# A change to a kernel

A Trainium2 kernel in Tile. Each change is traced through the code before it is run; then its result is given, and at the end why.

## The inputs

From the reference program:

~~~python
D_MODEL = 2048
BATCH = 1
SEQ = 256
DEPTH = 1
HG_HEADS = 16
HG_KDIM = 128
HG_VDIM = 128
HG_WIDTH = HG_HEADS * HG_KDIM
HG_CHUNK = 64
ATTN_GROUPS = ((128, 1), (512, 4), (2048, 16))
ATTN_HEADS_PER_GROUP = 4
HEAD_DIM = 128
ATTN_WIDTH = len(ATTN_GROUPS) * ATTN_HEADS_PER_GROUP * HEAD_DIM
ATTN_OUT = ATTN_HEADS_PER_GROUP * HEAD_DIM
ROPE_THETA = 10000.0
D_FF = 5632
CONV_WIDTH = 3
NORM_EPS = 1e-6
NEG_INF = -1e30
IN_COLS = 4 * HG_WIDTH + 3 * ATTN_WIDTH + 2 * D_MODEL
MIX_WIDTH = D_MODEL
LRU_WIDTH = MIX_WIDTH // 2
GMLP_WIDTH = MIX_WIDTH - LRU_WIDTH
IN_WIDTH = 2 * LRU_WIDTH + 2 * GMLP_WIDTH
LRU_HEADS = 8
LRU_HEAD_DIM = LRU_WIDTH // LRU_HEADS
CONV_WIDTH_2 = 4
CONV_LEFT = 2
LRU_C = 8.0
GMLP_HEADS = 8
GMLP_HEAD_DIM = GMLP_WIDTH // GMLP_HEADS
CHUNK = 128
PEER_HEADS = 8
PEER_KEYS = 128
PEER_EXPERTS = PEER_KEYS * PEER_KEYS
PEER_TOPK = 16
PEER_QDIM = 256
PEER_HALF = PEER_QDIM // 2
PEER_BLOCK = 128
EPS = 1e-6
_drawn_inputs = setup_inputs
def setup_inputs(seed=0):
    out = dict(first_inputs(seed))
    for name, value in second_inputs(seed + 1).items():
        if name != "x":
            out[name + "_2"] = value
    return out
def setup_inputs(seed=0):
    import zlib
    import numpy as np
    out = dict(_drawn_inputs(seed))
    spreads = {}
    factors = {'hg_norm_g': 3.499,
     'conv_b': 2.867,
     'lru_b_a_2': 33.788,
     'lru_b_x_2': 20.991,
     'gmlp_ln_g_2': 13.557,
     'gmlp_ln_b_2': 14.663,
     'final_norm_g_2': 7.974,
     'norm2_g': 2.683,
     'ffn_norm_g_2': 3.425}
    for name, (base, spread) in spreads.items():
        noise = np.random.default_rng([zlib.crc32(name.encode()), seed]).standard_normal(out[name].shape)
        drawn = base * np.exp(spread * noise) if base else spread * noise
        out[name] = __import__('jax').numpy.asarray(drawn.astype(out[name].dtype))
    for name, factor in factors.items():
        out[name] = (out[name] * factor).astype(out[name].dtype)
    return out
~~~

## The kernel

This version passes the check below. Parts that the changes do not touch are left out, as marked.

~~~python
import numpy as np
from contextlib import ExitStack
import concourse.bass as bass
import concourse.tile as tile
from concourse import mybir
F32 = mybir.dt.float32
F32R = mybir.dt.float32r
U32 = mybir.dt.uint32
AF = mybir.ActivationFunctionType
ALU = mybir.AluOpType
AX = mybir.AxisListType
PSUM = bass.MemoryType.PSUM
DRAM = bass.MemoryType.DRAM
T = 256
D = 2048
EPS = 1e-6
NEG = -1e30
DFF = 5632
NPAIR = DFF // 128
LEVELS = (64, 32, 16, 8, 4, 2, 1)
DILS = (1, 4, 16)
SCALE = 128 ** -0.5
VECS = [
# ... lines 24 to 27 left out
VOFF = {}
# ... lines 29 to 32 left out
NVEC = _o
def wstat(w):
    k, m = w.shape
    return np.ascontiguousarray(w.reshape(k // 128, 128, m // 128, 128).transpose(2, 1, 0, 3))
def wmov(w, n):
    k, m = w.shape
    return np.ascontiguousarray(w.reshape(k // 128, 128, m // n, n).transpose(2, 1, 0, 3))
# ... lines 40 to 86 left out
    tt = np.arange(T)[:, None]
    ss = np.arange(T)[None, :]
# ... lines 89 to 101 left out
class Build:
    def __init__(self, tc, I, out, taps=None):
        self.tc, self.nc, self.I, self.out = tc, tc.nc, I, out
        self.taps = taps or {}
        with ExitStack() as ctx:
            self.ctx = ctx
            self.run()
    def tap(self, name, ap):
        if name in self.taps:
            self.nc.sync.dma_start(self.taps[name], ap)
    def pool(self, name, bufs=1, side=None, space=None, ctx=None):
        kw = {}
        if side:
            kw["side"] = side
        if space is not None:
            kw["space"] = space
        else:
            kw["reuse_waits"] = "tile"
        return (ctx or self.ctx).enter_context(self.tc.tile_pool(name=name, bufs=bufs, **kw))
    def wload(self, src, shape):
# ... lines 122 to 125 left out
        raw = self.wp.tile([128, 1024], F32, name="raw", tag="raw", bufs=self.NRAW)
        pat = {2: "p (a b) -> p a b", 3: "p (a b c) -> p a b c"}[len(shape)]
        kw = dict(zip("abc", shape))
        rv = raw[:, :n].rearrange(pat, **kw)
        nc.sync.dma_start(rv, src)
        hi = self.wp.tile([128, 1024], F32R, name="whi", tag="whi", bufs=self.NHI)
        lo = self.wp.tile([128, 1024], F32R, name="wlo", tag="wlo", bufs=self.NLO)
        nc.scalar.copy(hi[:, :n], raw[:, :n])
        nc.vector.tensor_sub(lo[:, :n], raw[:, :n], hi[:, :n].bitcast(F32))
        return hi[:, :n].rearrange(pat, **kw), lo[:, :n].rearrange(pat, **kw)
    def mm(self, ps, pairs):
        n = len(pairs)
        for i, (a, b) in enumerate(pairs):
            self.nc.tensor.matmul(ps, a, b, start=(i == 0), stop=(i == n - 1))
    def proj(self, wsrc, X, kts, koff=0):
        ps = self.psmm()
        xh, xl = X
        n = len(kts)
        for k0 in range(0, n, 8):
            kk = kts[k0:k0 + 8]
            hi, lo = self.wload(wsrc[:, kk[0]:kk[-1] + 1, :], (len(kk), 128))
            for i, k in enumerate(kk):
                s, e = (k0 + i == 0), (k0 + i == n - 1)
                self.nc.tensor.matmul(ps[:, :T], hi[:, i], xh[:, k - koff], start=s, stop=False)
                self.nc.tensor.matmul(ps[:, :T], hi[:, i], xl[:, k - koff], start=False, stop=False)
                self.nc.tensor.matmul(ps[:, :T], lo[:, i], xh[:, k - koff], start=False, stop=e)
        return ps[:, :T]
    def projt(self, wsrc, X, n):
# ... lines 154 to 156 left out
        for k0 in range(0, 16, per):
            hi, lo = self.wload(wsrc[:, k0:k0 + per, :], (per, n))
            for i in range(per):
                k = k0 + i
                for tt, ps in enumerate((p0, p1)):
                    c = slice(tt * 128, tt * 128 + 128)
                    self.nc.tensor.matmul(ps[:, :n], xh[:, k, c], hi[:, i], start=(k == 0), stop=False)
                    self.nc.tensor.matmul(ps[:, :n], xh[:, k, c], lo[:, i], start=False, stop=False)
                    self.nc.tensor.matmul(ps[:, :n], xl[:, k, c], hi[:, i], start=False, stop=(k == 15))
        return p0[:, :n], p1[:, :n]
    def psmm(self):
        return self.ps.tile([128, 512], F32, name="mm", tag="mm", bufs=3)
    def psa(self):
        return self.ps.tile([128, 512], F32, name="pa", tag="pa", bufs=2)
    def psb(self):
        return self.ps.tile([128, 512], F32, name="pb", tag="pb", bufs=2)
    def pss(self):
        return self.ps.tile([128, 512], F32, name="pz", tag="pz", bufs=1)
    def colsum(self, ss):
        ps = self.pss()
        for tt in range(2):
            self.nc.tensor.matmul(ps[:, 2 * tt:2 * tt + 2], ss[:, tt * 128:tt * 128 + 128], self.ones2,
                                  start=True, stop=True)
        col = self.sm.tile([128, 2], F32, name="col", tag="col", bufs=4)
        self.nc.vector.tensor_copy(col, ps[:, 0:4:2])
        return col
    def pow_mh(self, out, x):
        n = x.shape[1]
        self.nc.gpsimd.tensor_tensor(out, x, self.mhalf[:, :n], op=ALU.pow)
    def rcol(self, col, n):
        t = self.sm.tile([128, 2], F32, name="rc0", tag="col", bufs=4)
        self.nc.vector.tensor_scalar(t, col, 1.0 / n, EPS, op0=ALU.mult, op1=ALU.add)
        r = self.sm.tile([128, 2], F32, name="rc", tag="rc", bufs=3)
        self.pow_mh(r, t)
        return r
    def bcast(self, col, name):
        ps = self.pss()
        for tt in range(2):
            self.nc.tensor.matmul(ps[:, tt * 128:tt * 128 + 128],
                                  col[:, tt:tt + 1].to_broadcast([128, 128]), self.ident,
                                  start=True, stop=True)
        b = self.sm.tile([128, T], F32, name=name, tag="rb", bufs=3)
        self.nc.scalar.copy(b, ps[:, :T])
        return b
    def vec(self, name, i=None, n=1):
        o, w = VOFF[name]
        if i is None:
            return self.pv[:, o:o + w]
        return self.pv[:, o + i:o + i + n]
    def split_tile(self):
        h = self.sp.tile([128, 16, T], F32R, name="sph", tag="sph")
        l = self.sp.tile([128, 16, T], F32R, name="spl", tag="spl")
        return h, l
    def split(self, X, k, src, scale=None):
        h, l = X
        if scale is None:
            self.nc.scalar.copy(h[:, k], src)
            self.nc.vector.tensor_sub(l[:, k], src, h[:, k].bitcast(F32))
        else:
            self.nc.scalar.activation(h[:, k], src, AF.Copy, scale=scale)
            self.nc.vector.scalar_tensor_tensor(l[:, k], src, scale, h[:, k].bitcast(F32),
                                                op0=ALU.mult, op1=ALU.subtract)
    def run(self):
        nc, tc = self.nc, self.tc
        self.NRAW, self.NHI, self.NLO = 5, 3, 3
        self.cp = self.pool("const")
        self.sm = self.pool("small")
        self.wp = self.pool("weights")
        self.sp = self.pool("splits", bufs=2)
        self.ps = self.pool("psum", bufs=1, space=PSUM)
        self.dr = self.pool("dram", bufs=1, space=DRAM)
        I = self.I
        self.pv = self.cp.tile([128, NVEC], F32, name="pvec")
        nc.sync.dma_start(self.pv, I["pvec"])
        self.ident = self.cp.tile([128, 128], F32, name="ident")
        self.ones2 = self.cp.tile([128, 2], F32, name="ones2")
        nc.vector.memset(self.ones2, 1.0)
        self.mhalf = self.cp.tile([128, 8], F32, name="mhalf")
        nc.vector.memset(self.mhalf, -0.5)
        self.mixer()
        self.ffn()
        self.second()
        self.peer()
    def mixer(self):
        nc, I = self.nc, self.I
        ctx = ExitStack()
        X = self.split_tile()
        O = self.split_tile()
        hgctx = ExitStack()
        at = self.pool("attn", side="right", ctx=ctx)
        hg = self.pool("hgrn", ctx=hgctx)
        self.hg = hg
        ss = self.sm.tile([128, T], F32, name="ss", tag="ss", bufs=2)
        for c in range(8):
            x = hg.tile([128, 2, T], F32, name="xin", tag="D", bufs=2)
            nc.sync.dma_start(x, I["xT"][:, 2 * c:2 * c + 2])
            sq = hg.tile([128, 2, T], F32, name="xsq", tag="M", bufs=2)
            nc.scalar.activation(sq, x, AF.Square)
            for j in range(2):
                k = 2 * c + j
                self.split(X, k, x[:, j], self.vec("norm1_g", k))
                if k == 0:
                    nc.gpsimd.tensor_copy(ss, sq[:, 0])
                else:
                    nc.gpsimd.tensor_add(ss, ss, sq[:, j])
            if c == 0:
                nc.sync.dma_start(self.ident, I["ident"])
        R = self.rcol(self.colsum(ss), D)
        Rb = self.bcast(R, "R1")
        p0 = self.vec("hg_lb_param", 0, 16)
        p1 = self.vec("hg_lb_param", 16, 16)
        pm = self.cp.tile([128, 8, 16], F32, name="lbtmp")
        nc.vector.tensor_max(pm[:, 0], p0, p1)
# ... lines 270 to 272 left out
        nc.vector.tensor_add(pm[:, 5], pm[:, 3], pm[:, 4])
        nc.vector.reciprocal(pm[:, 6], pm[:, 5])
        nc.vector.tensor_mul(pm[:, 7], pm[:, 4], pm[:, 6])
        lbc = self.cp.tile([128, 4, 16], F32, name="lbc")
# ... lines 277 to 282 left out
        hgn = self.cp.tile([128, 1], F32, name="hgn")
        nc.vector.tensor_scalar(hgn, self.vec("hg_norm_g"), 0.5, None, op0=ALU.mult)
        self.hgn = hgn
        lmask = hg.tile([128, 7, 128], F32, name="lmask")
        nc.sync.dma_start(lmask, I["lmask"])
        rmask = hg.tile([128, T], F32, name="rmask")
# ... lines 289 to 293 left out
        YB = self.attention(at, X, R, Rb)
        gt = self.pool("gates", ctx=ctx)
        ga = gt.tile([128, 16, T], F32, name="ga")
        gb = gt.tile([128, 16, T], F32, name="gb")
        for src, g in (("w_ga", ga), ("w_gb", gb)):
# ... lines 299 to 303 left out
        M = self.split_tile()
        for ob in range(16):
            pa = self.proj(I["w_pa"][ob], O, list(range(16)))
            pb = self.proj(I["w_pb"][ob], YB, list(range(4)))
            t = gt.tile([128, 2, T], F32, name="mixt", tag="mixt", bufs=2)
            nc.vector.scalar_tensor_tensor(t[:, 0], ga[:, ob], 1.0, pa, op0=ALU.add, op1=ALU.mult)
            nc.vector.scalar_tensor_tensor(t[:, 1], gb[:, ob], 1.0, pb, op0=ALU.add, op1=ALU.mult)
            nc.vector.tensor_add(t[:, 0], t[:, 0], t[:, 1])
            self.split(M, ob, t[:, 0])
        ctx.close()
        self.hp = self.pool("h")
        self.h = self.hp.tile([128, 16, T], F32, name="h")
        for c in range(2):
            nc.sync.dma_start(self.h[:, 8 * c:8 * c + 8], I["xT"][:, 8 * c:8 * c + 8])
        self.H1 = self.split_tile()
        ss = self.sm.tile([128, T], F32, name="ss1", tag="ss", bufs=2)
        for ob in range(16):
            ps = self.proj(I["w_out"][ob], M, list(range(16)))
            hk = self.h[:, ob]
            nc.vector.scalar_tensor_tensor(hk, ps, 0.5, hk, op0=ALU.mult, op1=ALU.add)
            self.split(self.H1, ob, hk, self.vec("norm2_g", ob))
            self.sumsq(ss, hk, ob)
        self.tap("h1", self.h)
        self.ss1 = ss
    def sumsq(self, ss, src, k, scale=1.0):
        sq = self.sm.tile([128, T], F32, name="sq", tag="sq", bufs=2)
        if k == 0:
            self.nc.scalar.activation(ss, src, AF.Square, scale=scale)
        else:
            self.nc.scalar.activation(sq, src, AF.Square, scale=scale)
            self.nc.gpsimd.tensor_add(ss, ss, sq)
    def hgrn_pair(self, p, X, O, R, Rb):
        nc, I, hg = self.nc, self.I, self.hg
        kts = list(range(16))
        def evac(src, tag, bufs):
            z = hg.tile([128, 2, T], F32, name=tag, tag=tag, bufs=bufs)
            for j in range(2):
                ps = self.proj(I[src][2 * p + j], X, kts)
                nc.vector.tensor_mul(z[:, j], ps, Rb)
            return z
        def tanh(z):
            t = hg.tile([128, 2, T], F32, name="th", tag="th", bufs=1)
            nc.scalar.activation(t, z, AF.Tanh, scale=0.5)
            return t
        q = evac("w_hq", "zq", 2)
        t = tanh(q)
        nc.vector.scalar_tensor_tensor(q, t, 1.0, q, op0=ALU.add, op1=ALU.mult)
        g = evac("w_hg", "zg", 2)
        t = tanh(g)
        nc.vector.scalar_tensor_tensor(g, t, 1.0, g, op0=ALU.add, op1=ALU.mult)
        v = hg.tile([128, 2, 2, 128], F32, name="hv", tag="hv", bufs=2)
        for tt, ps in enumerate(self.projt(I["w_hi"][p], X, 256)):
# ... lines 356 to 358 left out
        k = hg.tile([128, 2, T], F32, name="hk", tag="hk", bufs=2)
        G = hg.tile([128, 2, T], F32, name="hG", tag="hG", bufs=1)
# ... lines 361 to 367 left out
        A = hg.tile([128, 2, 2, 128], F32, name="hA", tag="hA", bufs=1)
        A01 = hg.tile([128, 2, 128], F32, name="hA01", tag="hA01", bufs=1)
        ps = self.psa()
        pv = ps.rearrange("p (j b t) -> p j b t", j=2, b=2)
# ... lines 372 to 377 left out
        E = hg.tile([128, 2, T], F32, name="hD", tag="D", bufs=2)
        M = hg.tile([128, 2, T], F32, name="hM", tag="M", bufs=2)
# ... lines 380 to 385 left out
        ps = self.psa()
# ... lines 387 to 389 left out
        for li, b in enumerate(LEVELS):
            E = hg.tile([128, 2, T], F32, name="hD", tag="D", bufs=2)
            M = hg.tile([128, 2, T], F32, name="hM", tag="M", bufs=2)
# ... lines 393 to 417 left out
        o = hg.tile([128, 4, 128], F32, name="ho", tag="ho", bufs=1)
        sq = hg.tile([128, 4, 128], F32, name="hsq", tag="hsq", bufs=1)
        oss = self.sm.tile([128, 3, 4], F32, name="oss", tag="oss", bufs=2)
# ... lines 421 to 430 left out
        of = hg.tile([128, 2, T], F32, name="hof", tag="hsq", bufs=1)
# ... lines 432 to 438 left out
    def attention(self, at, X, R, Rb):
        nc, I = self.nc, self.I
        cosR = at.tile([128, T], F32, name="cosR")
        sinR = at.tile([128, T], F32, name="sinR")
# ... lines 443 to 446 left out
        am0 = at.tile([128, 3, 128], F32, name="am0")
        am1 = at.tile([128, 3, 256], F32, name="am1")
        nc.sync.dma_start(am0, I["am0"])
        nc.sync.dma_start(am1, I["am1"])
        V = at.tile([128, 2, 1536], F32, name="av")
# ... lines 452 to 454 left out
        ybh = at.tile([128, 4, T], F32R, name="ybh")
        ybl = at.tile([128, 4, T], F32R, name="ybl")
        for hs in range(4):
            S0 = at.tile([128, 3, 128], F32, name="S0", tag="S0", bufs=2)
            S1 = at.tile([128, 3, 256], F32, name="S1", tag="S1", bufs=2)
            for g in range(3):
                hd = g * 4 + hs
                qk = at.tile([128, 2, T], F32, name="qk", tag="qk", bufs=2)
                for i, src in enumerate(("w_aq", "w_ak")):
                    ps = self.proj(I[src][hd], X, list(range(16)))
                    t = at.tile([128, T], F32, name="ropet", tag="ropet", bufs=2)
# ... lines 466 to 474 left out
            for tt, S in enumerate((S0, S1)):
                st = self.sm.tile([128, 4], F32, name="ast", tag="ast", bufs=2)
# ... lines 477 to 481 left out
                PT = at.tile([128, 2, 3, 128], F32, name="PT", tag="PT", bufs=1)
# ... lines 483 to 493 left out
                nc.scalar.copy(ybh[:, hs, c], po[:, :128])
                nc.vector.tensor_sub(ybl[:, hs, c], po[:, :128], ybh[:, hs, c].bitcast(F32))
        self.tap("ybh", ybh.bitcast(F32))
        return ybh, ybl
    def ffn(self):
        nc, I = self.nc, self.I
        ctx = ExitStack()
        fp = self.pool("ffn", ctx=ctx)
        R = self.rcol(self.colsum(self.ss1), D)
        Rb = self.bcast(R, "R2")
        kts = list(range(16))
        pad = []
        for i in range(4):
            z = fp.tile([128, T + 2], F32, name=f"hup{i}")
            nc.vector.memset(z[:, 0:2], 0.0)
            pad.append(z)
        cw = VOFF["conv_w"][0]
        ssf = self.sm.tile([128, T], F32, name="ssf", tag="ss", bufs=2)
        ssm = fp.tile([128, T], F32, name="ssm")
        self.gfm = self.cp.tile([128, 16], F32, name="gfm")
        nc.vector.tensor_mul(self.gfm, self.vec("norm_f_g"), self.vec("mix_norm_g_2"))
        groups = [(0, 16), (16, 16), (32, 12)]
        n = 0
        for gi, (i0, cnt) in enumerate(groups):
            ah = fp.tile([128, 16, T], F32R, name="ah", tag="ah", bufs=1)
            al = fp.tile([128, 16, T], F32R, name="al", tag="al", bufs=1)
            for ii in range(cnt):
                pr = i0 + ii
                cc = []
                for half in range(2):
# ... lines 524 to 526 left out
                    n += 1
                    nc.vector.tensor_mul(z[:, 2:], ps, Rb)
                    a = fp.tile([128, T], F32, name="cva", tag="cva", bufs=4)
                    nc.scalar.activation(a, z[:, 2:], AF.Identity, scale=self.pv[:, cw + 2 * 88 + ob:cw + 2 * 88 + ob + 1],
# ... lines 531 to 552 left out
        c = self.sm.tile([128, 4, 2], F32, name="cmx", bufs=1)
# ... lines 554 to 556 left out
        Rn = self.sm.tile([128, 2], F32, name="Rn", bufs=1)
# ... lines 558 to 566 left out
    def second(self):
        nc, I = self.nc, self.I
        ctx = ExitStack()
        sp = self.pool("blk2", ctx=ctx)
# ... lines 571 to 573 left out
        lp = sp.tile([128, 8, 16], F32, name="lamtmp")
# ... lines 575 to 587 left out
        c2 = sp.tile([128, 16], F32, name="lamc")
        nc.vector.scalar_tensor_tensor(c2, lp[:, 6], 2.0, lp[:, 7], op0=ALU.mult, op1=ALU.add)
        nc.vector.tensor_scalar(c2, c2, 4.0, None, op0=ALU.mult)
        tiny = sp.tile([128, 1], F32, name="tiny")
        nc.vector.memset(tiny, 1e-30)
        xp = sp.tile([128, T + 3], F32, name="xp0")
        xp2 = sp.tile([128, T + 3], F32, name="xp1")
# ... lines 595 to 597 left out
        xc = sp.tile([128, 8, T], F32, name="xc")
# ... lines 599 to 610 left out
        gv = sp.tile([128, 2, 1024], F32, name="gv")
# ... lines 612 to 614 left out
        hs = sp.tile([128, 8, T], F32, name="hs")
        for d in range(2):
            wa = sp.tile([128, 8, 128], F32, name="lwa", tag="lwa", bufs=1)
            wx = sp.tile([128, 8, 128], F32, name="lwx", tag="lwx", bufs=1)
            nc.sync.dma_start(wa, I["lru_wa"][:, 8 * d:8 * d + 8])
            nc.sync.dma_start(wx, I["lru_wx"][:, 8 * d:8 * d + 8])
            for hh in range(0, 8, 4):
                wt = sp.tile([128, 4, T], F32, name="lw", tag="lw", bufs=1)
                it = sp.tile([128, 4, T], F32, name="li", tag="li", bufs=1)
                st = sp.tile([128, 4, T], F32, name="ls", tag="ls", bufs=1)
                for j in range(4):
                    h = hh + j
                    u = d * 8 + h
                    ps = self.psa()
                    nc.tensor.matmul(ps[:, :T], wa[:, h], xc[:, h], start=True, stop=True)
                    nc.scalar.activation(wt[:, j], ps[:, :T], AF.Sigmoid, bias=self.vec("lru_b_a_2", u))
                    nc.scalar.activation(wt[:, j], wt[:, j], AF.Tanh, scale=c2[:, u:u + 1])
                    ps = self.psa()
                    nc.tensor.matmul(ps[:, :T], wx[:, h], xc[:, h], start=True, stop=True)
                    nc.scalar.activation(it[:, j], ps[:, :T], AF.Sigmoid, bias=self.vec("lru_b_x_2", u))
                nc.gpsimd.tensor_mul(it, it, xc[:, hh:hh + 4])
                nc.scalar.activation(st, wt, AF.Sqrt, bias=tiny)
                nc.vector.tensor_scalar(wt, wt, 1.0, None, op0=ALU.add)
                nc.vector.reciprocal(wt, wt)
                nc.gpsimd.tensor_mul(st, st, wt)
                nc.vector.scalar_tensor_tensor(it, st, 2.0, it, op0=ALU.mult, op1=ALU.mult)
                nc.vector.tensor_scalar(wt, wt, 2.0, -1.0, op0=ALU.mult, op1=ALU.add)
                for j in range(4):
                    h = hh + j
                    if d == 0:
                        nc.vector.tensor_tensor_scan(hs[:, h], wt[:, j], it[:, j], 0.0, op0=ALU.mult, op1=ALU.add)
                    else:
                        nc.vector.tensor_tensor_scan(st[:, j, ::-1], wt[:, j, ::-1], it[:, j, ::-1], 0.0,
                                                     op0=ALU.mult, op1=ALU.add)
                if d == 1:
                    nc.gpsimd.tensor_add(hs[:, hh:hh + 4], hs[:, hh:hh + 4], st)
        self.tap("hs", hs)
        lng = sp.tile([128, 1024], F32, name="lng")
        lnb = sp.tile([128, 1024], F32, name="lnb")
        bsb = sp.tile([128, 8, 128], F32, name="bsb")
        ws = sp.tile([128, 8, 128], F32, name="ws")
        for t_, n_ in ((lng, "ln_g"), (lnb, "ln_b"), (bsb.rearrange("p a b -> p (a b)"), "b_s")):
            s = I[n_]
            nc.sync.dma_start(t_, bass.AP(tensor=s.tensor, offset=s.offset, ap=[[0, 128], [1, 1024]]))
        nc.sync.dma_start(ws, I["w_s"])
        for tt in range(2):
            bs = self.sm.tile([128, 2, 6], F32, name="bst", tag="bst", bufs=2)
            ba = self.sm.tile([128, 4], F32, name="bag", tag="bag", bufs=2)
# ... lines 663 to 671 left out
        AB = self.split_tile()
        for ob in range(8):
            ps = self.proj(I["w_gr"][ob], N, kts)
            z = sp.tile([128, T], F32, name="gz", tag="gz", bufs=3)
# ... lines 676 to 679 left out
        for ob in range(8):
            ps = self.proj(I["w_gu"][ob], N, kts)
            z = sp.tile([128, T], F32, name="gz", tag="gz", bufs=3)
# ... lines 683 to 685 left out
            m = sp.tile([128, T], F32, name="gm", tag="gm", bufs=2)
            for tt in range(2):
                nc.tensor.matmul(pm[:, tt * 128:tt * 128 + 128], gv[:, tt, ob * 128:ob * 128 + 128], ws[:, ob],
                                 start=True, stop=True)
            nc.vector.tensor_add(m.rearrange("p (a b) -> p a b", a=2), pm[:, :T].rearrange("p (a b) -> p a b", a=2),
                                 bsb[:, ob:ob + 1, :].to_broadcast([128, 2, 128]))
            nc.vector.tensor_mul(z, z, m)
            self.split(AB, 8 + ob, z)
        H3 = self.split_tile()
        ss = self.sm.tile([128, T], F32, name="ss3", tag="ss", bufs=2)
        for ob in range(16):
            ps = self.proj(I["w_out2"][ob], AB, kts)
            hk = self.h[:, ob]
            nc.vector.tensor_add(hk, hk, ps)
            self.split(H3, ob, hk, self.vec("ffn_norm_g_2", ob))
            self.sumsq(ss, hk, ob)
        self.tap("h3", self.h)
        self.H3 = H3
        self.ss3 = ss
        ctx.close()
    def peer(self):
        nc, I, tc = self.nc, self.I, self.tc
# ... lines 708 to 710 left out
        gd = self.dr.tile([16, 128, 16, 8, 16], F32, name="gdram")
        R = self.rcol(self.colsum(self.ss3), D)
        Rb = self.bcast(R, "Rp")
        rctx = ExitStack()
        gp = self.pool("grid", ctx=rctx, side="right")
        tctx = ExitStack()
        rt = self.pool("route", ctx=tctx)
        iota = gp.tile([128, 128], F32, name="iota")
        nc.sync.dma_start(iota, I["iota"])
        keys = rt.tile([128, 16, 128], F32, name="keys")
        nc.sync.dma_start(keys, I["keys"])
        XN = self.split_tile()
        ijg = [gp.tile([128, 3, 8, 16], F32, name=f"ijg{tt}") for tt in range(2)]
        for h in range(8):
            ps_s = self.psa()
            psv = ps_s.rearrange("p (t q n) -> p t q n", t=2, q=2)
            for p in range(2):
                u = 2 * h + p
                ps = self.proj(I["w_q"][u], H3, kts)
                q = rt.tile([128, T], F32, name="pq", tag="pq", bufs=2)
                nc.vector.tensor_mul(q, ps, Rb)
                for tt in range(2):
                    nc.tensor.matmul(psv[:, tt, p], q[:, tt * 128:tt * 128 + 128], keys[:, u], start=True, stop=True)
            S = rt.tile([128, 2, 2, 128], F32, name="pS", tag="pS", bufs=2)
            nc.scalar.copy(S.rearrange("p a b c -> p (a b c)"), ps_s)
            top = rt.tile([128, 2, 2, 16], F32, name="top", tag="top", bufs=2)
            idx = rt.tile([128, 2, 2, 16], U32, name="idx", tag="idx", bufs=2)
# ... lines 738 to 745 left out
            idf = rt.tile([128, 2, 2, 16], F32, name="idf", tag="idf", bufs=2)
            nc.vector.tensor_copy(idf, idx)
            best = rt.tile([128, 2, 16], F32, name="best", tag="best", bufs=2)
            pos = rt.tile([128, 2, 16], U32, name="pos", tag="pos", bufs=2)
            for tt in range(2):
                c = rt.tile([128, 16, 16], F32, name="cand", tag="cand", bufs=2)
# ... lines 752 to 760 left out
            e = rt.tile([128, 2, 16], F32, name="pe", tag="pe", bufs=2)
            nc.vector.tensor_tensor(e, best, best[:, :, 0:1].to_broadcast([128, 2, 16]), op=ALU.subtract)
            es = rt.tile([128, 2, 2], F32, name="es", tag="es", bufs=2)
# ... lines 764 to 766 left out
            ab = rt.tile([128, 2, 2, 16], U32, name="ab", tag="ab", bufs=2)
            nc.vector.tensor_scalar(ab[:, 0], pos, 4, None, op0=ALU.logical_shift_right)
            nc.vector.tensor_scalar(ab[:, 1], pos, 15, None, op0=ALU.bitwise_and)
            abf = rt.tile([128, 2, 2, 16], F32, name="abf", tag="abf", bufs=2)
            nc.vector.tensor_copy(abf, ab)
            for tt in range(2):
                for w in range(2):
                    oh = rt.tile([128, 16, 16], F32, name="oh", tag="oh", bufs=2)
                    nc.vector.tensor_tensor(oh, abf[:, w, tt, :, None].to_broadcast([128, 16, 16]),
                                            iota[:, None, 0:16].to_broadcast([128, 16, 16]), op=ALU.is_equal)
                    nc.vector.tensor_tensor(oh, oh, idf[:, tt, w, None, :].to_broadcast([128, 16, 16]), op=ALU.mult)
                    nc.vector.reduce_sum(ijg[tt][:, w, h], oh, axis=AX.X)
                nc.vector.tensor_scalar(ijg[tt][:, 2, h], e[:, tt], es[:, 1, tt:tt + 1], None, op0=ALU.mult)
            for k in (2 * h, 2 * h + 1):
                xn = rt.tile([128, T], F32, name="xn", tag="xn", bufs=2)
                nc.vector.scalar_tensor_tensor(xn, self.h[:, k], self.vec("ffn_norm_g_2", k), Rb,
                                               op0=ALU.mult, op1=ALU.mult)
                self.split(XN, k, xn)
        for tt in range(2):
            self.tap(f"ijg{tt}", ijg[tt])
        tctx.close()
        pp = self.pool("peer", ctx=ctx)
        Hs = {}
        HB = [self.sp.tile([128, 16, T], F32, name=f"hid{i}", tag=("sph", "spl")[i]) for i in range(2)]
        def up(hgp):
            H = HB[hgp // 2 % 2][:, 8 * (hgp % 2):8 * (hgp % 2) + 8]
            for j in range(8):
                ps = self.proj(I["pu"][hgp * 8 + j], XN, kts)
                nc.scalar.activation(H[:, j], ps, AF.Gelu_apprx_tanh)
            Hs[hgp] = H
        def weigh(hgp):
            G = pp.tile([128, 16, 8, 16], F32, name="pG", tag="pG", bufs=1)
            nc.sync.dma_start(G.rearrange("p a b c -> p (a b c)"), gd[hgp].rearrange("p a b c -> p (a b c)"))
            H = Hs.pop(hgp)
            ah = pp.tile([128, 8, T], F32R, name="pah", tag="pah", bufs=1)
            al = pp.tile([128, 8, T], F32R, name="pal", tag="pal", bufs=1)
            for j in range(8):
                nc.vector.tensor_mul(H[:, j].rearrange("p (a b) -> p a b", a=16),
                                     H[:, j].rearrange("p (a b) -> p a b", a=16), G[:, :, j])
                self.split((ah, al), j, H[:, j])
            return ah, al
        def down(hgp, A):
            ah, al = A
            for ob in range(16):
                hi, lo = self.wload(I["pv"][hgp, ob], (8, 128))
                ps = self.psmm()
                for j in range(8):
                    nc.tensor.matmul(ps[:, :T], hi[:, j], ah[:, j], start=(j == 0), stop=False)
                    nc.tensor.matmul(ps[:, :T], hi[:, j], al[:, j], start=False, stop=False)
                    nc.tensor.matmul(ps[:, :T], lo[:, j], ah[:, j], start=False, stop=(j == 7))
                hk = self.h[:, ob]
                nc.vector.tensor_add(hk, hk, ps[:, :T])
                if hgp == 15:
                    self.sumsq(self.ss4, hk, ob)
        LAG = 3
        tr = []
        for hgp in range(LAG):
            up(hgp)
            if hgp == 0:
                for tt in range(2):
                    ps = self.psb()
                    for w in range(3):
                        nc.tensor.transpose(ps[:, w * 128:w * 128 + 128],
                                            ijg[tt][:, w].rearrange("p a b -> p (a b)"), self.ident)
                    t = gp.tile([128, 4, 128], F32, name="ijgT", tag="ijgT", bufs=2)
                    nc.scalar.copy(t[:, 0:3], ps[:, :384].rearrange("p (a b) -> p a b", a=3))
                    gh = gp.tile([128, 128], F32R, name="ghi", tag="ghi", bufs=2)
                    nc.scalar.copy(gh, ps[:, 256:384])
                    nc.vector.tensor_sub(t[:, 3], t[:, 2], gh.bitcast(F32))
                    tr.append((t, gh.bitcast(F32)))
        for tb in range(16):
            t, gh = tr[tb // 8]
            st = gp.tile([128, 128, 16], F32, name="gst", tag="gst", bufs=2)
            for t4 in range(4):
                ps = self.psb()
                for i in range(4):
                    tok = (tb % 8) * 16 + t4 * 4 + i
                    c = slice(tok, tok + 1)
                    A = gp.tile([128, 2, 128], F32R, name="gA", tag="gA", bufs=3)
                    B = gp.tile([128, 128], F32R, name="gB", tag="gB", bufs=3)
                    nc.vector.tensor_scalar(A[:, 0], iota, t[:, 0, c], gh[:, c], op0=ALU.is_equal, op1=ALU.mult)
                    nc.vector.tensor_scalar(A[:, 1], iota, t[:, 0, c], t[:, 3, c], op0=ALU.is_equal, op1=ALU.mult)
                    nc.vector.tensor_scalar(B, iota, t[:, 1, c], None, op0=ALU.is_equal)
                    nc.tensor.matmul(ps[:, i * 128:i * 128 + 128], A[:, 0], B, start=True, stop=False)
                    nc.tensor.matmul(ps[:, i * 128:i * 128 + 128], A[:, 1], B, start=False, stop=True)
                nc.scalar.copy(st[:, :, t4 * 4:t4 * 4 + 4].rearrange("p j t -> p t j"),
                               ps.rearrange("p (t j) -> p t j", t=4))
            nc.sync.dma_start(gd[:, :, tb].rearrange("g p j t -> p g (j t)"),
                              st.rearrange("p (g j) t -> p g (j t)", g=16))
        rctx.close()
        self.ss4 = self.sm.tile([128, T], F32, name="ss4", tag="ss", bufs=2)
        for hgp in range(16):
            A = weigh(hgp)
            down(hgp, A)
            if hgp + LAG < 16:
                up(hgp + LAG)
        self.tap("h4", self.h)
        R = self.rcol(self.colsum(self.ss4), D)
        Rb = self.bcast(R, "Rfin")
        for c in range(4):
            for k in range(4 * c, 4 * c + 4):
                hk = self.h[:, k]
                nc.vector.scalar_tensor_tensor(hk, hk, self.vec("final_norm_g_2", k), Rb, op0=ALU.mult, op1=ALU.mult)
            nc.sync.dma_start(self.out[:, 4 * c:4 * c + 4], self.h[:, 4 * c:4 * c + 4])
        ctx.close()
def kernel(**inputs):
    import concourse.bacc as bacc
    from concourse.bass_utils import run_bass_kernel_spmd
    arrays = host_layout(inputs)
    arrays.update(constants())
    nc = bacc.Bacc("TRN2", target_bir_lowering=False, num_devices=1)
    I = {}
    for n, a in arrays.items():
        I[n] = nc.dram_tensor("in_" + n, a.shape, mybir.dt.from_np(a.dtype), kind="ExternalInput").ap()
    out = nc.dram_tensor("out", (128, 16, T), F32, kind="ExternalOutput").ap()
    with tile.TileContext(nc) as tc:
# ... lines 883 to 887 left out
~~~

## The check

Each version is built for the chip and then run in the instruction-level simulator with its race detector on. The run must end, and the outputs must be finite and agree with the reference within bounds. A version can fail by a data race, a semaphore race, a deadlock, NaN or inf, wrong values, a read of memory that it has not written, or a refusal by the build. The simulator fills memory that was never written with NaN and refuses most reads of bytes that still belong to an earlier tile. Tile gives a tile its slot at its first write; tiles of one tag take their slots in the order in which the code first writes them, while other ready work may be reordered; a deadlock over slots is found when the kernel is built.

## Change 1, to the kernel above

~~~diff
--- before.py
+++ after.py
@@ -131,7 +131,9 @@
         hi = self.wp.tile([128, 1024], F32R, name="whi", tag="whi", bufs=self.NHI)
         lo = self.wp.tile([128, 1024], F32R, name="wlo", tag="wlo", bufs=self.NLO)
         nc.scalar.copy(hi[:, :n], raw[:, :n])
-        nc.vector.tensor_sub(lo[:, :n], raw[:, :n], hi[:, :n].bitcast(F32))
+        self.nlo += 1
+        eng = nc.gpsimd if self.nlo % self.lo_mod < self.lo_pool else nc.vector
+        eng.tensor_sub(lo[:, :n], raw[:, :n], hi[:, :n].bitcast(F32))
         return hi[:, :n].rearrange(pat, **kw), lo[:, :n].rearrange(pat, **kw)
     def mm(self, ps, pairs):
         n = len(pairs)
@@ -172,11 +174,10 @@
         return self.ps.tile([128, 512], F32, name="pb", tag="pb", bufs=2)
     def pss(self):
         return self.ps.tile([128, 512], F32, name="pz", tag="pz", bufs=1)
-    def colsum(self, ss):
+    def colsum(self, parts):
         ps = self.pss()
         for tt in range(2):
-            self.nc.tensor.matmul(ps[:, 2 * tt:2 * tt + 2], ss[:, tt * 128:tt * 128 + 128], self.ones2,
-                                  start=True, stop=True)
+            self.mm(ps[:, 2 * tt:2 * tt + 2], [(z[:, tt * 128:tt * 128 + 128], self.ones2) for z in parts])
         col = self.sm.tile([128, 2], F32, name="col", tag="col", bufs=4)
         self.nc.vector.tensor_copy(col, ps[:, 0:4:2])
         return col
@@ -219,6 +220,7 @@
     def run(self):
         nc, tc = self.nc, self.tc
         self.NRAW, self.NHI, self.NLO = 5, 3, 3
+        self.nlo, self.lo_mod, self.lo_pool = 0, 1, 0
         self.cp = self.pool("const")
         self.sm = self.pool("small")
         self.wp = self.pool("weights")
@@ -227,7 +229,6 @@
         self.dr = self.pool("dram", bufs=1, space=DRAM)
         I = self.I
         self.pv = self.cp.tile([128, NVEC], F32, name="pvec")
-        nc.sync.dma_start(self.pv, I["pvec"])
         self.ident = self.cp.tile([128, 128], F32, name="ident")
         self.ones2 = self.cp.tile([128, 2], F32, name="ones2")
         nc.vector.memset(self.ones2, 1.0)
@@ -246,21 +247,19 @@
         at = self.pool("attn", side="right", ctx=ctx)
         hg = self.pool("hgrn", ctx=hgctx)
         self.hg = hg
-        ss = self.sm.tile([128, T], F32, name="ss", tag="ss", bufs=2)
+        ss = []
         for c in range(8):
             x = hg.tile([128, 2, T], F32, name="xin", tag="D", bufs=2)
-            nc.sync.dma_start(x, I["xT"][:, 2 * c:2 * c + 2])
+            nc.scalar.dma_start(x, I["xT"][:, 2 * c:2 * c + 2])
+            if c == 0:
+                nc.scalar.dma_start(self.pv, I["pvec"])
             sq = hg.tile([128, 2, T], F32, name="xsq", tag="M", bufs=2)
-            nc.scalar.activation(sq, x, AF.Square)
+            nc.gpsimd.tensor_mul(sq, x, x)
             for j in range(2):
                 k = 2 * c + j
                 self.split(X, k, x[:, j], self.vec("norm1_g", k))
-                if k == 0:
-                    nc.gpsimd.tensor_copy(ss, sq[:, 0])
-                else:
-                    nc.gpsimd.tensor_add(ss, ss, sq[:, j])
-            if c == 0:
-                nc.sync.dma_start(self.ident, I["ident"])
+                ss.append(sq[:, j])
+        nc.scalar.dma_start(self.ident, I["ident"])
         R = self.rcol(self.colsum(ss), D)
         Rb = self.bcast(R, "R1")
         p0 = self.vec("hg_lb_param", 0, 16)
@@ -316,7 +315,7 @@
         for c in range(2):
             nc.sync.dma_start(self.h[:, 8 * c:8 * c + 8], I["xT"][:, 8 * c:8 * c + 8])
         self.H1 = self.split_tile()
-        ss = self.sm.tile([128, T], F32, name="ss1", tag="ss", bufs=2)
+        ss = []
         for ob in range(16):
             ps = self.proj(I["w_out"][ob], M, list(range(16)))
             hk = self.h[:, ob]
@@ -325,13 +324,13 @@
             self.sumsq(ss, hk, ob)
         self.tap("h1", self.h)
         self.ss1 = ss
-    def sumsq(self, ss, src, k, scale=1.0):
-        sq = self.sm.tile([128, T], F32, name="sq", tag="sq", bufs=2)
-        if k == 0:
-            self.nc.scalar.activation(ss, src, AF.Square, scale=scale)
+    def sumsq(self, parts, src, k, scale=1.0):
+        sq = self.sm.tile([128, T], F32, name="sq", tag=("sq" if 0 < k < 15 else "ss"), bufs=(2 if 0 < k < 15 else 4))
+        self.nc.scalar.activation(sq, src, AF.Square, scale=scale)
+        if 0 < k < 15:
+            self.nc.gpsimd.tensor_add(parts[0], parts[0], sq)
         else:
-            self.nc.scalar.activation(sq, src, AF.Square, scale=scale)
-            self.nc.gpsimd.tensor_add(ss, ss, sq)
+            parts.append(sq)
     def hgrn_pair(self, p, X, O, R, Rb):
         nc, I, hg = self.nc, self.I, self.hg
         kts = list(range(16))
@@ -508,8 +507,7 @@
             nc.vector.memset(z[:, 0:2], 0.0)
             pad.append(z)
         cw = VOFF["conv_w"][0]
-        ssf = self.sm.tile([128, T], F32, name="ssf", tag="ss", bufs=2)
-        ssm = fp.tile([128, T], F32, name="ssm")
+        ssf, ssm = [], []
         self.gfm = self.cp.tile([128, 16], F32, name="gfm")
         nc.vector.tensor_mul(self.gfm, self.vec("norm_f_g"), self.vec("mix_norm_g_2"))
         groups = [(0, 16), (16, 16), (32, 12)]
@@ -632,19 +630,20 @@
                     ps = self.psa()
                     nc.tensor.matmul(ps[:, :T], wx[:, h], xc[:, h], start=True, stop=True)
                     nc.scalar.activation(it[:, j], ps[:, :T], AF.Sigmoid, bias=self.vec("lru_b_x_2", u))
-                nc.gpsimd.tensor_mul(it, it, xc[:, hh:hh + 4])
                 nc.scalar.activation(st, wt, AF.Sqrt, bias=tiny)
-                nc.vector.tensor_scalar(wt, wt, 1.0, None, op0=ALU.add)
-                nc.vector.reciprocal(wt, wt)
-                nc.gpsimd.tensor_mul(st, st, wt)
-                nc.vector.scalar_tensor_tensor(it, st, 2.0, it, op0=ALU.mult, op1=ALU.mult)
-                nc.vector.tensor_scalar(wt, wt, 2.0, -1.0, op0=ALU.mult, op1=ALU.add)
                 for j in range(4):
                     h = hh + j
+                    w, i, q = wt[:, j], it[:, j], st[:, j]
+                    nc.gpsimd.tensor_mul(i, i, xc[:, h])
+                    nc.vector.tensor_scalar(w, w, 1.0, None, op0=ALU.add)
+                    nc.vector.reciprocal(w, w)
+                    nc.gpsimd.tensor_mul(q, q, w)
+                    nc.vector.scalar_tensor_tensor(i, q, 2.0, i, op0=ALU.mult, op1=ALU.mult)
+                    nc.vector.tensor_scalar(w, w, 2.0, -1.0, op0=ALU.mult, op1=ALU.add)
                     if d == 0:
-                        nc.vector.tensor_tensor_scan(hs[:, h], wt[:, j], it[:, j], 0.0, op0=ALU.mult, op1=ALU.add)
+                        nc.vector.tensor_tensor_scan(hs[:, h], w, i, 0.0, op0=ALU.mult, op1=ALU.add)
                     else:
-                        nc.vector.tensor_tensor_scan(st[:, j, ::-1], wt[:, j, ::-1], it[:, j, ::-1], 0.0,
+                        nc.vector.tensor_tensor_scan(q[:, ::-1], w[:, ::-1], i[:, ::-1], 0.0,
                                                      op0=ALU.mult, op1=ALU.add)
                 if d == 1:
                     nc.gpsimd.tensor_add(hs[:, hh:hh + 4], hs[:, hh:hh + 4], st)
@@ -692,7 +691,7 @@
             nc.vector.tensor_mul(z, z, m)
             self.split(AB, 8 + ob, z)
         H3 = self.split_tile()
-        ss = self.sm.tile([128, T], F32, name="ss3", tag="ss", bufs=2)
+        ss = []
         for ob in range(16):
             ps = self.proj(I["w_out2"][ob], AB, kts)
             hk = self.h[:, ob]
@@ -719,6 +718,7 @@
         nc.sync.dma_start(iota, I["iota"])
         keys = rt.tile([128, 16, 128], F32, name="keys")
         nc.sync.dma_start(keys, I["keys"])
+        self.lo_mod, self.lo_pool = 1, 1
         XN = self.split_tile()
         ijg = [gp.tile([128, 3, 8, 16], F32, name=f"ijg{tt}") for tt in range(2)]
         for h in range(8):
@@ -779,17 +779,23 @@
                 nc.vector.tensor_scalar(ijg[tt][:, 2, h], e[:, tt], es[:, 1, tt:tt + 1], None, op0=ALU.mult)
             for k in (2 * h, 2 * h + 1):
                 xn = rt.tile([128, T], F32, name="xn", tag="xn", bufs=2)
-                nc.vector.scalar_tensor_tensor(xn, self.h[:, k], self.vec("ffn_norm_g_2", k), Rb,
-                                               op0=ALU.mult, op1=ALU.mult)
-                self.split(XN, k, xn)
+                nc.gpsimd.tensor_mul(xn, self.h[:, k], Rb)
+                self.split(XN, k, xn, self.vec("ffn_norm_g_2", k))
         for tt in range(2):
             self.tap(f"ijg{tt}", ijg[tt])
+        self.lo_mod, self.lo_pool = 1, 0
         tctx.close()
         pp = self.pool("peer", ctx=ctx)
         Hs = {}
-        HB = [self.sp.tile([128, 16, T], F32, name=f"hid{i}", tag=("sph", "spl")[i]) for i in range(2)]
+        HB = []
+        for i in range(2):
+            z = self.sp.tile([128, 16, T], F32, name=f"hid{i}", tag=("sph", "spl")[i])
+            HB += [z[:, 0:8], z[:, 8:16]]
+        for i in range(2):
+            z = pp.tile([128, 8, T], F32, name=f"hidx{i}")
+            HB.append(z)
         def up(hgp):
-            H = HB[hgp // 2 % 2][:, 8 * (hgp % 2):8 * (hgp % 2) + 8]
+            H = HB[hgp % 6]
             for j in range(8):
                 ps = self.proj(I["pu"][hgp * 8 + j], XN, kts)
                 nc.scalar.activation(H[:, j], ps, AF.Gelu_apprx_tanh)
@@ -818,7 +824,7 @@
                 nc.vector.tensor_add(hk, hk, ps[:, :T])
                 if hgp == 15:
                     self.sumsq(self.ss4, hk, ob)
-        LAG = 3
+        LAG = 5
         tr = []
         for hgp in range(LAG):
             up(hgp)
@@ -828,33 +834,28 @@
                     for w in range(3):
                         nc.tensor.transpose(ps[:, w * 128:w * 128 + 128],
                                             ijg[tt][:, w].rearrange("p a b -> p (a b)"), self.ident)
-                    t = gp.tile([128, 4, 128], F32, name="ijgT", tag="ijgT", bufs=2)
-                    nc.scalar.copy(t[:, 0:3], ps[:, :384].rearrange("p (a b) -> p a b", a=3))
-                    gh = gp.tile([128, 128], F32R, name="ghi", tag="ghi", bufs=2)
-                    nc.scalar.copy(gh, ps[:, 256:384])
-                    nc.vector.tensor_sub(t[:, 3], t[:, 2], gh.bitcast(F32))
-                    tr.append((t, gh.bitcast(F32)))
+                    t = gp.tile([128, 3, 128], F32, name="ijgT", tag="ijgT", bufs=2)
+                    nc.scalar.copy(t, ps[:, :384].rearrange("p (a b) -> p a b", a=3))
+                    tr.append(t)
         for tb in range(16):
-            t, gh = tr[tb // 8]
+            t = tr[tb // 8]
             st = gp.tile([128, 128, 16], F32, name="gst", tag="gst", bufs=2)
             for t4 in range(4):
                 ps = self.psb()
                 for i in range(4):
                     tok = (tb % 8) * 16 + t4 * 4 + i
                     c = slice(tok, tok + 1)
-                    A = gp.tile([128, 2, 128], F32R, name="gA", tag="gA", bufs=3)
-                    B = gp.tile([128, 128], F32R, name="gB", tag="gB", bufs=3)
-                    nc.vector.tensor_scalar(A[:, 0], iota, t[:, 0, c], gh[:, c], op0=ALU.is_equal, op1=ALU.mult)
-                    nc.vector.tensor_scalar(A[:, 1], iota, t[:, 0, c], t[:, 3, c], op0=ALU.is_equal, op1=ALU.mult)
-                    nc.vector.tensor_scalar(B, iota, t[:, 1, c], None, op0=ALU.is_equal)
-                    nc.tensor.matmul(ps[:, i * 128:i * 128 + 128], A[:, 0], B, start=True, stop=False)
-                    nc.tensor.matmul(ps[:, i * 128:i * 128 + 128], A[:, 1], B, start=False, stop=True)
+                    A = gp.tile([128, 128], F32, name="gA", tag="gA", bufs=4)
+                    B = gp.tile([128, 128], F32, name="gB", tag="gB", bufs=4)
+                    nc.vector.tensor_scalar(A, iota, t[:, 0, c], t[:, 2, c], op0=ALU.is_equal, op1=ALU.mult)
+                    nc.gpsimd.tensor_scalar(B, iota, t[:, 1, c], None, op0=ALU.is_equal)
+                    nc.tensor.matmul(ps[:, i * 128:i * 128 + 128], A, B, start=True, stop=True)
                 nc.scalar.copy(st[:, :, t4 * 4:t4 * 4 + 4].rearrange("p j t -> p t j"),
                                ps.rearrange("p (t j) -> p t j", t=4))
             nc.sync.dma_start(gd[:, :, tb].rearrange("g p j t -> p g (j t)"),
                               st.rearrange("p (g j) t -> p g (j t)", g=16))
         rctx.close()
-        self.ss4 = self.sm.tile([128, T], F32, name="ss4", tag="ss", bufs=2)
+        self.ss4 = []
         for hgp in range(16):
             A = weigh(hgp)
             down(hgp, A)
@@ -879,7 +880,7 @@
     for n, a in arrays.items():
         I[n] = nc.dram_tensor("in_" + n, a.shape, mybir.dt.from_np(a.dtype), kind="ExternalInput").ap()
     out = nc.dram_tensor("out", (128, 16, T), F32, kind="ExternalOutput").ap()
-    with tile.TileContext(nc) as tc:
+    with tile.TileContext(nc, schedule_with_timeline_sim=True) as tc:
         Build(tc, I, out)
     r = run_bass_kernel_spmd(nc, [{"in_" + n: a for n, a in arrays.items()}], core_ids=[0])
     y = np.asarray(r.results[0]["out"]).reshape(128, 16, T)
~~~

### Trace

1. The diff, in order.
- `wload`: the `lo` subtraction goes to Pool or DVE through `self.nlo`, `lo_mod` and `lo_pool`.
- `colsum`: takes a list and runs one accumulation chain per half into the `pz` bank.
- `run`: new counters; the `pvec` load leaves this place.
- `mixer`: loads move to the scalar queue; the squares move to Pool; the running sum `ss` becomes a list of 16 slices of tag `M`.
- `sumsq`: two partial tiles in tag `ss`, bufs 4; tag `sq` keeps bufs 2.
- `ffn`: `ssf, ssm` become lists.
- `second`: the LRU chain runs per head slice; `ss` is a list.
- `peer`: lo work on Pool during routing; `xn` on Pool and scaled in `split`; six H buffers and LAG 5; F32 one-hot operands, B on Pool; `ss4` is a list.
- `kernel`: `schedule_with_timeline_sim=True`.

2. `wload`. With `lo_mod, lo_pool = 0 mod 1` settings, `nlo % 1 < 0` is false, so DVE is chosen. With `1, 1`, `0 < 1` picks Pool. All three counters are set in `run` before `self.mixer()`. The operands are SBUF tiles, which Pool may access. No PSUM operand appears. This closes.

3. `pvec`. The tile `self.pv` is first read by `self.vec("norm1_g", k)` in `split`, traced after `nc.scalar.dma_start(self.pv, I["pvec"])` at c = 0. `ident` is loaded after the loop and first read in `bcast`, later still. Both reads have an earlier writer under the same name. `ones2` is still a memset in `run`. This closes.

4. The squares in `mixer`. Each trip allocates `sq = hg.tile([128, 2, T], ..., tag="M", bufs=2)`, written by `nc.gpsimd.tensor_mul(sq, x, x)`. Then `ss.append(sq[:, j])` stores a view, and nothing in the loop consumes it.
- c = 0: the first M slot; views 0 and 1.
- c = 1: the second M slot; views 2 and 3.
- c = 2: a third M tile, views 4 and 5, needs a slot of c = 0.
- c = 7: views 14 and 15; eight tiles in all have been asked for, with two slots.
In the earlier version the adds into `ss` were the last readers of each `sq`, so a slot came back each trip. Those adds are removed, and the only readers are now the matmuls in `self.colsum(ss)`, traced after the loop.

5. Question: can a slot of c = 0 come back before the c = 2 write? A tile is released after all its accessors. The accessors of the c = 0 tile are the Pool multiply and four matmuls: parts 0 and 1 for tt = 0, and the same for tt = 1.
The loop in `colsum` is `for tt in range(2)` outside, with `self.mm(... for z in parts)` inside. So the PE order is tt 0 parts 0 to 15, then tt 1 parts 0 to 15.
The tt = 1 matmul of part 0 stands behind the tt = 0 matmul of part 15, which reads the c = 7 tile. Part 4 of tt = 0 already needs the c = 2 tile. The c = 2 write waits for the c = 0 release, the release waits for tt = 1 part 0, and that waits behind tt = 0 part 4, which waits for the c = 2 write. The cycle is closed.

6. Question: could other ready work be reordered to break the cycle, by running tt = 1 parts 0 to 3 early? Both chains write one `pz` tile, columns 0:2 and 2:4, in the same bank and quadrants, and TensorE instructions on one bank keep their queue order. Opening tt = 1 inside tt = 0 would also, by the Trainium skill's PSUM page, let its first matmul clear the has_written bits of the open tt = 0 group, so the next tt = 0 matmul would overwrite its sum. The code's order is the one to be kept. Tag `M` cannot be skipped either: its tiles are first written in code order, with bufs=2 on every printed use. The later `hM` tiles only queue behind. Eight live tiles against two slots stay stuck, whichever scheduler simulation is on.

7. `x` in tag `D`: its readers are the Pool multiply and the `split` operations of its own trip, so it comes back. Only `M` is affected.

8. `sumsq`. For k = 0 and k = 15 the tile is of tag `ss`, otherwise of `sq`. At k = 0 `parts.append(sq)` creates `parts[0]`; at k = 1 to 14 Pool adds into it; at k = 15 a second part is appended. `ss1` holds two `ss` slots until `colsum(self.ss1)`. Two lists in `ffn` would hold four, equal to bufs=4; the calls in `ffn` are partly left out. `ss3` and `ss4` hold two each and are consumed by printed `colsum` calls. No overcommit shows in the printed lines.

9. LRU chain. For j = 0, 1 and 3 the slices `w, i, q` are written by the activations and `Sqrt` before the per-slice work. For d = 1 the scan writes `q` after `i` was formed from it, and the add reads `st` after all four scans. Pool and DVE read slices through Tile's dependencies. This closes.

10. Peer buffers. `HB` has six entries. `up(0..4)` fills 0 to 4; after `down(0)`, `up(5)` fills entry 5; after `down(1)`, `up(6)` takes entry 0, which `weigh(0)` read earlier. The last, `up(15)`, takes 15 % 6 = 3, last used by group 9, at loop trip 10. The order is safe.

11. Peer operands. `xn = h * Rb`, then `split` applies `ffn_norm_g_2` as a per-partition scale on ScalarE and DVE, the same product. In the grid, A and B are both F32 and t has three rows: 0 and 1 indices, 2 weight. Each matmul is a complete group with start and stop. Pool's `tensor_scalar` reads `iota` and `t`, both in SBUF. This closes.

12. Space. `hidx0` and `hidx1` add 16 KiB, `ss` adds 2 KiB, and the grid tiles shrink by about 2.5 KiB. Peak in `peer`: weights 44, splits 64, h 16, grid 26.5, peer 40, which is 190.5 KiB; `small` is near 9.5 and `const` a few more. About 204 KiB against roughly 208 is suggested, but NVEC is in left-out lines, so the byte total cannot be formed.

13. Weighing. The certain fault is in `mixer`: `ss.append(sq[:, j])` keeps eight tiles of tag `M` live until `colsum`, with two slots. It is the first computation in the kernel and depends on no hidden line or timing. The slot wait closes on itself, and such a cycle is found when the kernel is built. The space question ranks below it. The forecast is a deadlock over slots.

Verdict before the run: it deadlocks (chance of passing: 4 in 100).

### Result

The version deadlocked.

~~~text
DeadlockException: Deadlock detected!
Tile xin_121 (needed by I-122, InstDMACopy from kernel.py::253) is waiting for a slot of tag 'D' of pool 'hgrn' (bufs=2); all of that tag's slots are held by xin_105, xin_113.
Tile xsq_107 (needed by I-108, InstTensorTensor from kernel.py::257) is waiting for a slot of tag 'M' of pool 'hgrn' (bufs=2); all of that tag's slots are held by xsq_91, xsq_99.
Tile whi_411 (needed by I-413, InstTensorCopy from kernel.py::133) is waiting for a slot of tag 'whi' (without tag= or offset=, a tile's tag is its name) of pool 'weights' (bufs=3); all of that tag's slots are held by whi_251, whi_313, whi_379.
Tile raw_566 (needed by I-567, InstDMACopy from kernel.py::130) is waiting for a slot of tag 'raw' (without tag= or offset=, a tile's tag is its name) of pool 'weights' (bufs=5); all of that tag's slots are held by raw_409, raw_439, raw_476, raw_506, raw_536.
If the tiles on a line above must be live at the same time, raise bufs= for their tag or give some of them another tag.
  line 883, in kernel: with tile.TileContext(nc, schedule_with_timeline_sim=True) as tc:
~~~

## Trying a fix

Steps 4 to 6 already found this fault. The message's xsq_107 is the third tile of tag 'M' (bufs=2), blocked by xsq_91 and xsq_99, whose last readers wait in colsum. The xin_121 line follows: the Pool square reading xin_105 has no output slot. The whi and raw lines are likely only the queue behind.

~~~diff
--- before.py
+++ after.py
@@ -248,5 +248,5 @@
         hg = self.pool("hgrn", ctx=hgctx)
         self.hg = hg
-        ss = []
+        ss = [self.sm.tile([128, T], F32, name=f"ssx{j}", tag="ss", bufs=4) for j in range(2)]
         for c in range(8):
             x = hg.tile([128, 2, T], F32, name="xin", tag="D", bufs=2)
@@ -254,10 +254,15 @@
             if c == 0:
                 nc.scalar.dma_start(self.pv, I["pvec"])
-            sq = hg.tile([128, 2, T], F32, name="xsq", tag="M", bufs=2)
-            nc.gpsimd.tensor_mul(sq, x, x)
+            if c == 0:
+                for j in range(2):
+                    nc.gpsimd.tensor_mul(ss[j], x[:, j], x[:, j])
+            else:
+                sq = hg.tile([128, 2, T], F32, name="xsq", tag="M", bufs=2)
+                nc.gpsimd.tensor_mul(sq, x, x)
             for j in range(2):
                 k = 2 * c + j
                 self.split(X, k, x[:, j], self.vec("norm1_g", k))
-                ss.append(sq[:, j])
+                if c > 0:
+                    nc.gpsimd.tensor_add(ss[j], ss[j], sq[:, j])
         nc.scalar.dma_start(self.ident, I["ident"])
         R = self.rcol(self.colsum(ss), D)
~~~

Each square tile is now last read by two Pool adds of its own trip, so tag M cycles through two slots. Only two tiles of tag ss stay live until colsum, within the four that sumsq already asks for, so no bytes are added; raising M to eight would add 12 KiB. The squares stay on Pool and colsum still takes a list. The remaining risks are the byte total, which rests on left-out lines, and a later fault of the large change that the deadlock hid. Chance of passing: 77 in 100.

The patched version passed the check.

The run confirms that the slot cycle is gone, and no later fault of the kind that the try feared showed in the check; the patched version was not run on a chip. The patch cures the fault: the first trip's squares go straight into two `ss` tiles and later ones are added there. It gives up part of the change, since 14 adds return to Pool and `colsum` gets two parts instead of 16.

## Why change 1 failed

A slot returns only after all accessors of its tile, which is a rule of Tile; `bufs=2` gives the number of slots. Before the change the Pool adds into `ss` were the last readers of each `sq`, inside the loop, so a slot came back without any matmul. The views kept for `colsum` took that protection away.

On a chip. The build stops while the instructions are being ordered, so no program exists and nothing reaches a chip.

The trace in hindsight. Steps 4 and 5 decided it, and they hold.

Step 7 is false where it says "so it comes back. Only `M` is affected." The third trip's Pool multiply is a reader of `x` and has no slot for its output, so its `x` stays held, and tag `D` fills as well.

Step 8 rests partly on left-out lines of `ffn`, and step 12 could not form its byte total. The patched version keeps `bufs=4` for `ss` and adds no bytes, and it passed. So the slots of `ss` suffice and the space fits, though the exact total stays unknown.

To carry over. When a running sum is replaced by a list of tile views consumed after the loop, count the live tiles against `bufs` of their tag. Then follow the order of the late readers to see whether a slot can be released before the first tile beyond `bufs` is written; here that is the third.
